# A change to a kernel

A Trainium2 kernel in Tile. Each change is traced through the code before it is run; then its result is given, and at the end why.

## The reference

~~~python
import numpy as np
def setup_inputs():
    batch, seq, dim = 32, 1024, 2048
    return {
        "grad_output": np.random.randn(batch, seq, dim).astype(np.float32),
    }
def reference(grad_output: np.ndarray) -> np.ndarray:
    return np.sum(grad_output, axis=(0, 1)).astype(np.float32)
import numpy as _np_drawn
_drawn = setup_inputs
def setup_inputs():
    _np_drawn.random.seed(23049383)
    return _drawn()
~~~

## The kernel

This version passes the check below.

~~~python
from contextlib import ExitStack
import concourse.bass as bass
import concourse.tile as tile
from concourse import mybir
from concourse._compat import with_exitstack
P = 128
ROWS = 8
RING = 3
FOLDS = (3, 3, 3)
PAIR = 2
SINGLE = (2, 1)
PLACES = (0, 3, 8, 11, 6, 13, 14)
N = 512
HALF = 256
@with_exitstack
def kernel_body(
    ctx: ExitStack,
    tc: tile.TileContext,
    grad_output: bass.AP,
    out: bass.AP,
):
    nc = tc.nc
    fp32 = mybir.dt.float32
    D = out.shape[-1]
    flat = grad_output.rearrange("b s d -> (b s) d")
    R = flat.shape[0]
    G = P // 4
    W = ROWS * D
    tail_rows = sum(FOLDS) + PAIR + sum(SINGLE) + 1
    n_bulk = R // P // ROWS - (1 + tail_rows) // ROWS
    c1, c2 = 2 * N, 2 * N + 2 * HALF
    assert R % (P * ROWS) == 0 and tail_rows == 2 * ROWS - 1 and n_bulk % RING == 0
    assert D == c2 + 2 * HALF
    add = mybir.AluOpType.add
    def sb(name, cols):
        return nc.alloc_sbuf_tensor(name, [P, cols], fp32).ap()
    def ps(name):
        return nc.alloc_psum_tensor(name, [P, N], fp32).ap()
    ring = sb("ring", RING * W)
    sumrow = sb("sumrow", D)
    ones = sb("ones", P)
    zero = sb("zero", N)
    warm = sb("warm", 8)
    res1 = ring[:, (n_bulk - 1) % RING * W :][:, :N]
    res = ring[:, (n_bulk - 1) % RING * W + N :][:, : D - c1]
    acc1, acc2, acc3 = ps("acc1"), ps("acc2"), ps("acc3")
    ends = (c1, c2, D)
    sem = nc.alloc_semaphore
    full = [sem(f"full{s}") for s in range(RING)]
    fold_in = [sem(f"fold_in{k}") for k in range(len(FOLDS))]
    pair_in, paired = sem("pair_in"), sem("paired")
    summed, moved = sem("summed"), sem("moved")
    single_in = [sem(f"single_in{k}") for k in range(len(SINGLE))]
    part_in = [sem(f"part_in{k}") for k in range(3)]
    part_done = [sem(f"part_done{k}") for k in range(3)]
    part_res = [sem(f"part_res{k}") for k in range(3)]
    cons, folded, free, taken = sem("cons"), sem("folded"), sem("free"), sem("taken")
    stored, warm_in, first_in = sem("stored"), sem("warm_in"), sem("first_in")
    def wait(engine, semaphore, value):
        engine.wait_ge(semaphore, value).then_inc(semaphore, -value)
    def slot(s, r0, r1):
        return ring[:, s * W + r0 * D : s * W + r1 * D]
    row = 0
    def load(dst, m, semaphore):
        nonlocal row
        src = flat[row : row + m * P]
        row += m * P
        if m > 1:
            src = src.rearrange("(p m) d -> p (m d)", p=P)
        return nc.sync.dma_start(out=dst, in_=src).then_inc(semaphore, 16)
    tc.no_tile_sem_insts.add(load(sumrow[:], 1, first_in).ins.name)
    for i in range(RING):
        tc.no_tile_sem_insts.add(load(slot(i, 0, ROWS), ROWS, full[i]).ins.name)
    tc.close()
    tc.compile()
    for i in range(RING, n_bulk):
        nc.sync.wait_ge(free, i - RING + 2)
        load(slot(i % RING, 0, ROWS), ROWS, full[i % RING])
    sizes = FOLDS + (PAIR,) + SINGLE
    tail = []
    for k, semaphore in enumerate(fold_in + [pair_in] + single_in):
        s, q = divmod(PLACES[k], ROWS)
        if q == 0:
            nc.sync.wait_ge(free, n_bulk - RING + 2 + s)
        s = (n_bulk + s) % RING
        assert q + sizes[k] <= ROWS
        load(slot(s, q, q + sizes[k]), sizes[k], semaphore)
        tail.append(slot(s, q, q + sizes[k]))
    s, q = divmod(PLACES[-1], ROWS)
    last = slot((n_bulk + s) % RING, q, q + 1)
    for semaphore, c0, c in zip(part_in, (0,) + ends, ends):
        nc.sync.dma_start(out=last[:, c0:c], in_=flat[row:, c0:c]).then_inc(semaphore, 16)
    wait(nc.sync, free, 1 + n_bulk)
    nc.vector.memset(ones[:], 1.0).then_inc(warm_in, 1)
    nc.vector.memset(zero[:], 0.0).then_inc(cons, 1)
    def fold(rows, m):
        while m > 2:
            h = m // 2
            nc.vector.tensor_tensor(
                out=rows[:, : h * D], in0=rows[:, : h * D],
                in1=rows[:, (m - h) * D : m * D], op=add,
            )
            nc.vector.drain()
            m -= h
        wait(nc.vector, taken, 1)
        nc.vector.tensor_tensor(
            out=sumrow[:], in0=rows[:, :D], in1=rows[:, D : 2 * D], op=add
        ).then_inc(folded, 1)
    wait(nc.vector, first_in, 16)
    nc.vector.sem_inc(folded, 1)
    with nc.vector.Fori(0, n_bulk // RING):
        for s in range(RING):
            wait(nc.vector, full[s], 16)
            fold(slot(s, 0, ROWS), ROWS)
    for k, rows in enumerate(tail[: len(FOLDS)]):
        wait(nc.vector, fold_in[k], 16)
        fold(rows, FOLDS[k])
    pair = tail[len(FOLDS)]
    wait(nc.vector, pair_in, 16)
    nc.vector.tensor_tensor(
        out=pair[:, :D], in0=pair[:, :D], in1=pair[:, D:], op=add
    ).then_inc(paired, 1)
    wait(nc.vector, taken, 1)
    wait(nc.vector, summed, 1)
    nc.vector.tensor_copy(
        out=acc3[: 2 * G, :HALF], in_=acc2[: 2 * G, HALF:]
    ).then_inc(moved, 1)
    wait(nc.tensor, cons, 1)
    for sums, m in (acc1, P), (acc2, 2 * G):
        nc.tensor.matmul(
            sums[:m, :], lhsT=ones[:, :m], rhs=zero[:, :], start=True, stop=False,
            skip_group_check=True,
        )
    def matmul(sums, g, rhs, stop=False):
        return nc.tensor.matmul(
            sums[g * G : (g + 1) * G, :], lhsT=ones[:, :G], rhs=rhs, start=False,
            stop=stop, tile_position=(0, g * G), skip_group_check=True,
        )
    def sum_row(row):
        for h in range(2):
            matmul(acc1, 2 + h, row[:, h * N : (h + 1) * N])
        halves = row[:, c1:].rearrange("p (k h x) -> p h k x", k=2, x=HALF)
        for h in range(2):
            ins = matmul(acc2, h, halves[:, h, :, :])
        return ins
    def filler():
        nc.tensor.matmul(
            acc3[:, :], lhsT=ones[:], rhs=zero[:], start=True, stop=False,
            skip_group_check=True,
        )
    with nc.tensor.Fori(0, 1 + n_bulk):
        wait(nc.tensor, folded, 1)
        nc.tensor.sem_inc(free, 1)
        sum_row(sumrow).then_inc(taken, 1)
    with nc.tensor.Fori(0, len(FOLDS)):
        for _ in range(3):
            filler()
        wait(nc.tensor, folded, 1)
        sum_row(sumrow).then_inc(taken, 1)
    wait(nc.tensor, single_in[0], 16)
    for q in range(SINGLE[0]):
        sum_row(tail[-2][:, q * D : (q + 1) * D])
    wait(nc.tensor, paired, 1)
    sum_row(pair[:, :D])
    wait(nc.tensor, single_in[1], 16)
    sum_row(tail[-1]).then_inc(summed, 1)
    wait(nc.tensor, part_in[0], 16)
    for h in range(2):
        ins = matmul(acc1, 2 + h, last[:, h * N : (h + 1) * N], stop=True)
    ins.then_inc(part_done[0], 1)
    wait(nc.tensor, moved, 1)
    for k, sums in (1, acc2[:, :HALF]), (2, acc3[:, :HALF]):
        wait(nc.tensor, part_in[k], 16)
        for h in range(2):
            c0 = ends[k - 1] + h * HALF
            ins = matmul(sums, h, last[:, c0 : c0 + HALF], stop=True)
        ins.then_inc(part_done[k], 2)
    wait(nc.scalar, warm_in, 1)
    nc.scalar.copy(out=warm[:], in_=ones[:, :8])
    wait(nc.scalar, part_done[0], 1)
    nc.scalar.copy(out=res1[2 * G :, :], in_=acc1[2 * G :, :]).then_inc(part_res[0], 1)
    for k in (1, 2):
        c0 = ends[k - 1] - c1
        sums = (acc2, acc3)[k - 1]
        wait(nc.vector, part_done[k], 1)
        nc.vector.tensor_copy(
            out=res[:1, c0 : c0 + HALF], in_=sums[:1, :HALF]
        ).then_inc(part_res[k], 1)
        wait(nc.scalar, part_done[k], 1)
        nc.scalar.copy(
            out=res[:1, c0 + HALF : c0 + 2 * HALF], in_=sums[G : G + 1, :HALF]
        ).then_inc(part_res[k], 1)
    wait(nc.sync, part_res[0], 1)
    nc.sync.dma_start(
        out=out[:c1].rearrange("(g x) -> g x", x=N), in_=res1[2 * G :: G, :]
    ).then_inc(stored, 16)
    for k in (1, 2):
        c0, c = ends[k - 1], 2 * HALF
        wait(nc.sync, part_res[k], 2)
        nc.sync.dma_start(
            out=out[c0 : c0 + c].rearrange("(g x) -> g x", g=1),
            in_=res[:1, c0 - c1 : c0 - c1 + c],
        ).then_inc(stored, 16)
    wait(nc.sync, stored, 48)
_INS = ['grad_output']
_OUTS = [((2048,), 'float32')]
def kernel(**inputs):
    import numpy as _np
    import concourse.bacc as _bacc
    import concourse.tile as _tile
    from concourse import mybir as _mybir
    from concourse.bass_utils import run_bass_kernel_spmd as _run
    nc = _bacc.Bacc("TRN2", target_bir_lowering=False, num_devices=1)
    arrays, args = {}, []
    for name in _INS:
        a = _np.ascontiguousarray(inputs[name])
        if a.dtype.kind in "iu":
            a = a.astype(_np.int64)
        arrays[f"in_{name}_dram"] = a
        args.append(nc.dram_tensor(f"in_{name}_dram", a.shape, _mybir.dt.from_np(a.dtype), kind="ExternalInput").ap())
    for i, (shape, dtype) in enumerate(_OUTS):
        dt = _mybir.dt.from_np(_np.dtype(dtype))
        args.append(nc.dram_tensor(f"out_{i}_dram", shape, dt, kind="ExternalOutput").ap())
    with _tile.TileContext(nc) as tc:
        kernel_body(tc, *args)
    r = _run(nc, [arrays], core_ids=[0])
    got = tuple(r.results[0][f"out_{i}_dram"] for i in range(len(_OUTS)))
    return got[0]
~~~

## The check

Each version is built for the chip and then run in the instruction-level simulator with its race detector on. The run must end, and the outputs must be finite and agree with the reference within bounds. A version can fail by a data race, a semaphore race, a deadlock, NaN or inf, wrong values, a read of memory that it has not written, or a refusal by the build. The simulator fills memory that was never written with NaN and refuses most reads of bytes that still belong to an earlier tile. Tile gives a tile its slot at its first write; tiles of one tag take their slots in the order in which the code first writes them, while other ready work may be reordered; a deadlock over slots is found when the kernel is built.

## Change 1, to the kernel above

~~~diff
--- before.py
+++ after.py
@@ -4,14 +4,13 @@
 from concourse import mybir
 from concourse._compat import with_exitstack
 P = 128
+X = 256
 ROWS = 8
 RING = 3
-FOLDS = (3, 3, 3)
-PAIR = 2
+FOLDS = (4, 4)
+PAIR = 3
 SINGLE = (2, 1)
-PLACES = (0, 3, 8, 11, 6, 13, 14)
-N = 512
-HALF = 256
+PLACES = (0, 4, 8, 11, 13, 14)
 @with_exitstack
 def kernel_body(
     ctx: ExitStack,
@@ -28,9 +27,11 @@
     W = ROWS * D
     tail_rows = sum(FOLDS) + PAIR + sum(SINGLE) + 1
     n_bulk = R // P // ROWS - (1 + tail_rows) // ROWS
-    c1, c2 = 2 * N, 2 * N + 2 * HALF
+    N = 2 * X
+    c1 = 4 * X
+    ends = (c1, c1 + N, D)
     assert R % (P * ROWS) == 0 and tail_rows == 2 * ROWS - 1 and n_bulk % RING == 0
-    assert D == c2 + 2 * HALF
+    assert D == c1 + 2 * N
     add = mybir.AluOpType.add
     def sb(name, cols):
         return nc.alloc_sbuf_tensor(name, [P, cols], fp32).ap()
@@ -41,10 +42,9 @@
     ones = sb("ones", P)
     zero = sb("zero", N)
     warm = sb("warm", 8)
-    res1 = ring[:, (n_bulk - 1) % RING * W :][:, :N]
-    res = ring[:, (n_bulk - 1) % RING * W + N :][:, : D - c1]
-    acc1, acc2, acc3 = ps("acc1"), ps("acc2"), ps("acc3")
-    ends = (c1, c2, D)
+    res1 = ring[:, (n_bulk - 1) % RING * W :][:, :X]
+    res = ring[:, (n_bulk - 1) % RING * W + X :][:, : D - c1]
+    acc, acc1, acc2 = ps("acc"), ps("acc1"), ps("acc2")
     sem = nc.alloc_semaphore
     full = [sem(f"full{s}") for s in range(RING)]
     fold_in = [sem(f"fold_in{k}") for k in range(len(FOLDS))]
@@ -53,7 +53,7 @@
     single_in = [sem(f"single_in{k}") for k in range(len(SINGLE))]
     part_in = [sem(f"part_in{k}") for k in range(3)]
     part_done = [sem(f"part_done{k}") for k in range(3)]
-    part_res = [sem(f"part_res{k}") for k in range(3)]
+    left_res, right_res = sem("left_res"), sem("right_res")
     cons, folded, free, taken = sem("cons"), sem("folded"), sem("free"), sem("taken")
     stored, warm_in, first_in = sem("stored"), sem("warm_in"), sem("first_in")
     def wait(engine, semaphore, value):
@@ -93,7 +93,7 @@
     wait(nc.sync, free, 1 + n_bulk)
     nc.vector.memset(ones[:], 1.0).then_inc(warm_in, 1)
     nc.vector.memset(zero[:], 0.0).then_inc(cons, 1)
-    def fold(rows, m):
+    def fold(rows, m, dst=sumrow, semaphore=folded):
         while m > 2:
             h = m // 2
             nc.vector.tensor_tensor(
@@ -102,10 +102,11 @@
             )
             nc.vector.drain()
             m -= h
-        wait(nc.vector, taken, 1)
+        if dst is sumrow:
+            wait(nc.vector, taken, 1)
         nc.vector.tensor_tensor(
-            out=sumrow[:], in0=rows[:, :D], in1=rows[:, D : 2 * D], op=add
-        ).then_inc(folded, 1)
+            out=dst[:, :D], in0=rows[:, :D], in1=rows[:, D : 2 * D], op=add
+        ).then_inc(semaphore, 1)
     wait(nc.vector, first_in, 16)
     nc.vector.sem_inc(folded, 1)
     with nc.vector.Fori(0, n_bulk // RING):
@@ -117,44 +118,33 @@
         fold(rows, FOLDS[k])
     pair = tail[len(FOLDS)]
     wait(nc.vector, pair_in, 16)
-    nc.vector.tensor_tensor(
-        out=pair[:, :D], in0=pair[:, :D], in1=pair[:, D:], op=add
-    ).then_inc(paired, 1)
+    fold(pair, PAIR, pair, paired)
     wait(nc.vector, taken, 1)
-    wait(nc.vector, summed, 1)
-    nc.vector.tensor_copy(
-        out=acc3[: 2 * G, :HALF], in_=acc2[: 2 * G, HALF:]
-    ).then_inc(moved, 1)
     wait(nc.tensor, cons, 1)
-    for sums, m in (acc1, P), (acc2, 2 * G):
+    def clear(sums):
         nc.tensor.matmul(
-            sums[:m, :], lhsT=ones[:, :m], rhs=zero[:, :], start=True, stop=False,
+            sums[:, :], lhsT=ones[:], rhs=zero[:], start=True, stop=False,
             skip_group_check=True,
         )
-    def matmul(sums, g, rhs, stop=False):
+    def matmul(sums, g, rhs, start=False, stop=False):
         return nc.tensor.matmul(
-            sums[g * G : (g + 1) * G, :], lhsT=ones[:, :G], rhs=rhs, start=False,
+            sums[g * G : (g + 1) * G, :], lhsT=ones[:, :G], rhs=rhs, start=start,
             stop=stop, tile_position=(0, g * G), skip_group_check=True,
         )
+    def groups(row):
+        return row.rearrange("p (k g x) -> p g k x", k=2, x=X)
     def sum_row(row):
-        for h in range(2):
-            matmul(acc1, 2 + h, row[:, h * N : (h + 1) * N])
-        halves = row[:, c1:].rearrange("p (k h x) -> p h k x", k=2, x=HALF)
-        for h in range(2):
-            ins = matmul(acc2, h, halves[:, h, :, :])
+        for g in range(4):
+            ins = matmul(acc, g, groups(row)[:, g, :, :])
         return ins
-    def filler():
-        nc.tensor.matmul(
-            acc3[:, :], lhsT=ones[:], rhs=zero[:], start=True, stop=False,
-            skip_group_check=True,
-        )
+    clear(acc)
     with nc.tensor.Fori(0, 1 + n_bulk):
         wait(nc.tensor, folded, 1)
         nc.tensor.sem_inc(free, 1)
         sum_row(sumrow).then_inc(taken, 1)
     with nc.tensor.Fori(0, len(FOLDS)):
         for _ in range(3):
-            filler()
+            clear(acc2)
         wait(nc.tensor, folded, 1)
         sum_row(sumrow).then_inc(taken, 1)
     wait(nc.tensor, single_in[0], 16)
@@ -165,43 +155,45 @@
     wait(nc.tensor, single_in[1], 16)
     sum_row(tail[-1]).then_inc(summed, 1)
     wait(nc.tensor, part_in[0], 16)
-    for h in range(2):
-        ins = matmul(acc1, 2 + h, last[:, h * N : (h + 1) * N], stop=True)
+    for g in range(4):
+        ins = matmul(acc1[:, :X], g, groups(last)[:, g, 0, :], True, True)
     ins.then_inc(part_done[0], 1)
     wait(nc.tensor, moved, 1)
-    for k, sums in (1, acc2[:, :HALF]), (2, acc3[:, :HALF]):
+    for k in (1, 2):
         wait(nc.tensor, part_in[k], 16)
-        for h in range(2):
-            c0 = ends[k - 1] + h * HALF
-            ins = matmul(sums, h, last[:, c0 : c0 + HALF], stop=True)
+        for g in (2 * k - 2, 2 * k - 1):
+            ins = matmul(acc2[:, :X], g, groups(last)[:, g, 1, :], stop=True)
         ins.then_inc(part_done[k], 2)
     wait(nc.scalar, warm_in, 1)
     nc.scalar.copy(out=warm[:], in_=ones[:, :8])
-    wait(nc.scalar, part_done[0], 1)
-    nc.scalar.copy(out=res1[2 * G :, :], in_=acc1[2 * G :, :]).then_inc(part_res[0], 1)
+    wait(nc.scalar, summed, 1)
+    nc.scalar.copy(out=acc2[:, :X], in_=acc[:, X:]).then_inc(moved, 2)
+    left = nc.alloc_sbuf_tensor("left", [P, X], fp32).ap()
+    wait(nc.vector, moved, 1)
+    nc.vector.tensor_copy(out=left[:], in_=acc[:, :X])
+    nc.vector.drain()
+    wait(nc.vector, part_done[0], 1)
+    nc.vector.tensor_tensor(
+        out=res1[:, :], in0=left[:], in1=acc1[:, :X], op=add
+    ).then_inc(left_res, 1)
     for k in (1, 2):
-        c0 = ends[k - 1] - c1
-        sums = (acc2, acc3)[k - 1]
-        wait(nc.vector, part_done[k], 1)
-        nc.vector.tensor_copy(
-            out=res[:1, c0 : c0 + HALF], in_=sums[:1, :HALF]
-        ).then_inc(part_res[k], 1)
-        wait(nc.scalar, part_done[k], 1)
-        nc.scalar.copy(
-            out=res[:1, c0 + HALF : c0 + 2 * HALF], in_=sums[G : G + 1, :HALF]
-        ).then_inc(part_res[k], 1)
-    wait(nc.sync, part_res[0], 1)
+        for g, engine, copy in (
+            (2 * k - 2, nc.vector, nc.vector.tensor_copy),
+            (2 * k - 1, nc.scalar, nc.scalar.copy),
+        ):
+            wait(engine, part_done[k], 1)
+            copy(
+                out=res[:1, g * X : (g + 1) * X], in_=acc2[g * G : g * G + 1, :X]
+            ).then_inc(right_res, 1)
+    wait(nc.sync, left_res, 1)
     nc.sync.dma_start(
-        out=out[:c1].rearrange("(g x) -> g x", x=N), in_=res1[2 * G :: G, :]
+        out=out[:c1].rearrange("(g x) -> g x", x=X), in_=res1[::G, :]
     ).then_inc(stored, 16)
-    for k in (1, 2):
-        c0, c = ends[k - 1], 2 * HALF
-        wait(nc.sync, part_res[k], 2)
-        nc.sync.dma_start(
-            out=out[c0 : c0 + c].rearrange("(g x) -> g x", g=1),
-            in_=res[:1, c0 - c1 : c0 - c1 + c],
-        ).then_inc(stored, 16)
-    wait(nc.sync, stored, 48)
+    wait(nc.sync, right_res, 4)
+    nc.sync.dma_start(
+        out=out[c1:].rearrange("(g x) -> g x", g=1), in_=res[:1, :]
+    ).then_inc(stored, 16)
+    wait(nc.sync, stored, 32)
 _INS = ['grad_output']
 _OUTS = [((2048,), 'float32')]
 def kernel(**inputs):
~~~

### Trace

1. Hunks in order.
 - Constants: `X = 256`, `FOLDS = (4, 4)`, `PAIR = 3`, `PLACES = (0, 4, 8, 11, 13, 14)`.
 - `N`, `c1` and `ends` become local names.
 - `res1` is X wide, and `res` starts at column X of ring slot 2.
 - The PSUM tensors are `acc`, `acc1` and `acc2`, one 2 KiB bank each.
 - `part_res` becomes `left_res` and `right_res`.
 - `fold` gains `dst` and `semaphore`, and the pair goes through it.
 - The vector wait on `summed` and the copy into `acc3` are removed.
 - `clear` replaces the zeroing matmuls and `filler`; `sum_row` makes four column-group matmuls into `acc`.
 - The end uses `acc1` with start=True, a scalar copy acc to acc2, a new SBUF tensor `left`, and two stores.

2. Row counts. `tail_rows` = 8+3+3+1 = 15 = 2*8-1. R = 32768, so n_bulk = 32-2 = 30, divisible by 3. Rows are 1+240+15 = 256, which is all of R/P. D = 1024+1024 satisfies the new assert. `N` is set before `ps` and `zero` use it, `HALF` has no remaining use, and `ends` = (1024, 1536, 2048) precedes its `zip`.

3. Tail placement. Sizes are (4,4,3,2,1). Places 0 and 4 fill rows 0-3 and 4-7 of slot (30+0)%3 = 0. Places 8, 11 and 13 take rows 0-2, 3-4 and 5 of slot 1, and `last` is row 6 there. Nothing overlaps, and 4+4 <= 8 holds. Is the slot free when reloaded? Place 0 waits `free` >= 29; `free` is t+2 once tile t is folded, so tile 27 (slot 0) is done. Place 8 waits for 30, which is tile 28 (slot 1). Slot 2 last held tile 29 and receives no tail load.

4. `fold` by hand. m=4: h=2, rows 0-1 += rows 2-3, drain, m=2, then the final add into sumrow. Pair: m=3, h=1, row 0 += row 2, drain, m=2, then row 0 = row 0 + row 1 written to `dst[:, :D]`, with `paired` incremented. All three rows are counted. Input and output of the last add coincide exactly. The read after write has `nc.vector.drain()` between the two instructions.

5. `taken` and `folded`. Tensor increments `taken` 31+2 = 33 times; vector takes 30+2 and one final wait, 33. With `dst` being `pair`, the `is sumrow` test skips a wait, matching a row that never touches sumrow. `folded`: 1+30+2 = 33 increments, 31+2 waits. `free` ends at 31 and sync takes 31.

6. Layout of sums. "(k g x)" gives column k*1024 + g*256 + x. For g=3 the rhs is [128, 2, 256], columns 768-1023 and 1792-2047, into acc[96:128, 0:512]: 512 values, one bank. Lhs `ones[:, :32]` at tile position (0,96) agrees with the output's start partition. Column sums land as acc[32g.., :256] = output g*256, and acc[32g.., 256:] = output 1024+g*256.

7. Written-bits of `acc`. `clear(acc)` has 128 rows by 512 columns and start=True, so zero is written and the bit set on all quadrants and columns. Every `sum_row` matmul has start=False and accumulates. None starts again in that bank.

8. Written-bits of `acc2`. The fillers, now `clear(acc2)` three times in each of two trips, end with zeros and all bits set. Scalar then writes acc2[:, :X] from acc[:, X:]. The Trainium skill's PSUM page says engine writes leave the bits alone, so matmuls with start=False add to the copied sums. Is the scalar write ordered after the last clear? Scalar waits `summed`, attached to the last `sum_row` matmul; matmuls complete in program order, so every clear is earlier.

9. `acc1`. Four start=True matmuls, one per quadrant, each write 256 columns from `groups(last)[:, g, 0, :]`, columns 0-1023, exactly part_in[0]. A start in quadrant g clears only that quadrant's bits. Only acc1[:, :X] is read, so the unwritten other half is never touched.

10. `last` in the right half. k=1 uses g=0,1: columns 1024-1535, which is part 1. k=2 uses g=2,3: columns 1536-2047, part 2. Each follows its own `part_in[k]` wait.

11. `moved` has two takers. Scalar increments by 2 on completion; tensor and vector each wait for 1 and subtract 1. There is a single increment, and whichever takes first leaves 1 for the other. `part_done[k]` likewise gets 2 for vector and scalar; `part_done[0]` gets 1 for vector only. `summed` has one increment and scalar as its sole taker. `right_res` is waited at 4, the sum of all four copies, so no subset can satisfy it. `stored` waits 32 for two DMAs.

12. Bank conflicts around the move. Scalar reads bank acc and writes bank acc2 while PE may write acc1: distinct banks. Vector reads acc[:, :X] on the same quadrants that scalar reads; is that ordered? `wait(nc.vector, moved, 1)` follows the scalar copy's completion, and PE writes acc no more after `summed`. The vector add reads acc1 after `part_done[0]`, attached to its last matmul.

13. Bank acc2 at the end. After part_done[1], vector reads partition 0 and scalar partition 32, quadrants 0 and 1, while PE may be writing quadrants 2 and 3 for k=2. Same bank, three engines. The Trainium skill's PSUM page measures the collision per bank × quadrant and finds different quadrants of one bank clean. For k=2, vector may be reading quadrant 2 while scalar is still in quadrant 1, or scalar quadrant 3 while vector is in 0: always separate. PE has finished quadrants 2 and 3 by part_done[2].

14. Operand legality. The add takes `left` (SBUF) and acc1 (PSUM), one PSUM input, fp32. PSUM writes by scalar are fp32. Copies from partitions 64 and 96 into partition 0 have one partition each and start on quadrant bounds. `left` is written by `tensor_copy`, then drained, before the add reads it.

15. Space. ring 196608 + sumrow 8192 + ones 512 + zero 2048 + warm 32 = 207392; `left` adds 1024: 208416. Against about 208 KiB that leaves about 4,400 bytes. `left` is allocated after `tc.close()`; the printed lines show no rule for that, so a small doubt stays.

16. Outputs. res1 occupies slot 2 columns 0-255 and res columns 256-1279, disjoint. Tile 29's reads precede both: on vector `nc.vector.drain()` stands between them and the write of res1, and scalar's writes follow through folded, tensor and `summed`. `res1[::G, :]` is 4 by 256, matching out[:1024]. res[:1] holds g*256 for g=0..3, matching out[1024:]. Stores wait on left_res and right_res.

17. Progress. Tensor waits `moved` from scalar, which needs only `warm_in` and `summed`; vector needs `moved` and then `part_done[0]`, issued by tensor before its own wait on `moved`. No cycle arises.

18. Weighing: no fault was found. The riskiest new access is PE writing acc2 quadrants 2 and 3 while vector and scalar read quadrants 0 and 1; `acc2[g * G : g * G + 1, :X]` with g tied to k keeps the quadrants apart. Remaining doubt is a bank-wide checker and the late allocation. A pass is forecast.

Verdict before the run: it passes the check (chance of passing: 76 in 100).

### Result

The version passed the check.

## Why change 1 passed

A near version failed with a data race:

~~~text
PsumBankConflict: PSUM bank conflict (core 0): Activation READ(acc) and the earlier PE WRITE(acc) both use PSUM bank 0, partitions 0-31, and nothing orders them: the earlier instruction is PE instruction #156 and engine Activation is only synchronized with PE instructions through #155.
Prior Instruction I-249 :  PE Matmult out=[dt.float32@acc_set:[[512, 32], [1, 256]]] in=[dt.float32@ring_set+28672:[[49152, 128], [1, 256]], dt.float32@ones_set:[[128, 128], [1, 32]]] start_tensor_calc=False stop_tensor_calc=True tile_size=(128, 32) tile_position=(0, 0) 
[cut]
~~~

From that version to this one:

~~~diff
--- before.py
+++ after.py
@@ -45,5 +45,5 @@
     res1 = ring[:, (n_bulk - 1) % RING * W :][:, :X]
     res = ring[:, (n_bulk - 1) % RING * W + X :][:, : D - c1]
-    acc, acc2 = ps("acc"), ps("acc2")
+    acc, acc1, acc2 = ps("acc"), ps("acc1"), ps("acc2")
     sem = nc.alloc_semaphore
     full = [sem(f"full{s}") for s in range(RING)]
@@ -127,7 +127,7 @@
             skip_group_check=True,
         )
-    def matmul(sums, g, rhs, stop=False):
+    def matmul(sums, g, rhs, start=False, stop=False):
         return nc.tensor.matmul(
-            sums[g * G : (g + 1) * G, :], lhsT=ones[:, :G], rhs=rhs, start=False,
+            sums[g * G : (g + 1) * G, :], lhsT=ones[:, :G], rhs=rhs, start=start,
             stop=stop, tile_position=(0, g * G), skip_group_check=True,
         )
@@ -157,5 +157,5 @@
     wait(nc.tensor, part_in[0], 16)
     for g in range(4):
-        ins = matmul(acc[:, :X], g, groups(last)[:, g, 0, :], stop=True)
+        ins = matmul(acc1[:, :X], g, groups(last)[:, g, 0, :], True, True)
     ins.then_inc(part_done[0], 1)
     wait(nc.tensor, moved, 1)
@@ -168,7 +168,13 @@
     nc.scalar.copy(out=warm[:], in_=ones[:, :8])
     wait(nc.scalar, summed, 1)
-    nc.scalar.copy(out=acc2[:, :X], in_=acc[:, X:]).then_inc(moved, 1)
-    wait(nc.scalar, part_done[0], 1)
-    nc.scalar.copy(out=res1[:, :], in_=acc[:, :X]).then_inc(left_res, 1)
+    nc.scalar.copy(out=acc2[:, :X], in_=acc[:, X:]).then_inc(moved, 2)
+    left = nc.alloc_sbuf_tensor("left", [P, X], fp32).ap()
+    wait(nc.vector, moved, 1)
+    nc.vector.tensor_copy(out=left[:], in_=acc[:, :X])
+    nc.vector.drain()
+    wait(nc.vector, part_done[0], 1)
+    nc.vector.tensor_tensor(
+        out=res1[:, :], in0=left[:], in1=acc1[:, :X], op=add
+    ).then_inc(left_res, 1)
     for k in (1, 2):
         for g, engine, copy in (
~~~

The easiest break was PE opening the last row's left part while Activation empties `acc`. `wait(nc.scalar, summed, 1)` orders `nc.scalar.copy(out=acc2[:, :X], in_=acc[:, X:])` only after the final `sum_row`; the part_in[0] matmuls come later on PE, and nothing holds them back. Here they go to another bank: `matmul(acc1[:, :X], g, groups(last)[:, g, 0, :], True, True)`. PE therefore writes `acc` no more after `summed`. Since `acc1` is never cleared, start=True makes each matmul overwrite; vector adds `left` and `acc1`.

In the near version those matmuls targeted `acc[:, :X]`. The message shows PE #156 writing 256 columns of `acc`, partitions 0-31, from ring offset 28672 (slot 1, row 6: `last`), with Activation synchronized only through #155. The message does not print the read's columns; it is very likely the copy of `acc[:, X:]`, because the later one waited on `part_done[0]`. Different columns do not help: the message and the Trainium skill's PSUM page both key the conflict on bank and quadrant. Vector's own read of `acc` stays apart from Activation's through `wait(nc.vector, moved, 1)`.

On a chip. No chip run of this version is shown, and a pass in the simulator leaves that open.

The trace in hindsight. The forecast was right. Step 12 decided it: it separated `acc` from `acc1` and noted that PE leaves `acc` alone after `summed`, exactly what the near version lacked. Step 1 has one false line, "`N`, `c1` and `ends` become local names": `c1` and `ends` were already set inside `kernel_body`; only `N` moved in. The totals recount correctly: 33 for `taken` and `folded`, 31 for `free`, 208416 bytes. The pass settles, for the checker, both doubts in step 18: engines in different quadrants of `acc2` were accepted, and so was allocating `left` after `tc.close()`.

To carry over. When a change lets one engine read a PSUM accumulator early, check whether later matmuls still write that bank in the same quadrants, even in other columns, and whether the semaphore the reader waits on covers them.
